# A change to a kernel

A Trainium2 kernel in raw Bass. Each change is traced through the code before it is run; then its result is given, and at the end why.

## The inputs

From the reference program:

~~~python
D_MODEL = 1024
BATCH = 1
SEQ = 1024
DEPTH = 2
D_MIX = D_MODEL
DN_HEADS = 4
DN_DK = 128
DN_DV = 128
DN_CONV = 4
DN_CHUNK = 64
DN_WIDTH = DN_HEADS * DN_DV
DN_KEY_WIDTH = DN_HEADS * DN_DK
GLA_HEADS = 4
GLA_DK = 64
GLA_DV = 128
GLA_GATE_RANK = 16
GLA_TAU = 16.0
GLA_CHUNK = 16
GLA_WIDTH = GLA_HEADS * GLA_DV
GLA_KEY_WIDTH = GLA_HEADS * GLA_DK
IN_SIZES = (DN_KEY_WIDTH, DN_KEY_WIDTH, DN_WIDTH,
            DN_WIDTH,
            DN_HEADS, DN_HEADS,
            GLA_KEY_WIDTH, GLA_KEY_WIDTH, GLA_WIDTH,
            GLA_WIDTH,
            GLA_GATE_RANK)
D_IN_PROJ = 3 * 512 + 512 + 4 + 4 + 256 + 256 + 512 + 512 + 16
DEEPNORM_ALPHA = (2.0 * DEPTH) ** 0.25
DEEPNORM_BETA = (8.0 * DEPTH) ** -0.25
NORM_EPS = 1e-6
GRID_W = 64
N_HEADS = 16
HEAD_DIM = D_MODEL // N_HEADS
NA_ROWS = 8
NA_COLS = 16
NA_QCOLS = NA_COLS
NA_KCOLS = 2 * NA_COLS
GQA_KV_HEADS = 4
GQA_GROUP = N_HEADS // GQA_KV_HEADS
Q_BLOCK = 128
ROPE_THETA = 10000.0
N_GROUPS = 4
TOP_K = 2
def setup_inputs(seed=0):
    out = dict(first_inputs(seed))
    for name, value in second_inputs(seed + 1).items():
        if name != "x":
            out[name + "_2"] = value
    return out
def setup_inputs(seed=0):
    import zlib
    import numpy as np
    out = dict(_drawn_inputs(seed))
    spreads = {}
    factors = {'gla_gate_b': 3.873,
     'dn_norm_g': 7.421,
     'gla_norm_g': 6.919,
     'ada_b_2': 4.082,
     'na_rpb_2': 8.0,
     'gqa_q_norm_2': 33.707,
     'gqa_k_norm_2': 28.215,
     'moe_b_group_2': 8.0,
     'moe_b_expert_2': 6.409}
    for name, (base, spread) in spreads.items():
        noise = np.random.default_rng([zlib.crc32(name.encode()), seed]).standard_normal(out[name].shape)
        drawn = base * np.exp(spread * noise) if base else spread * noise
        out[name] = __import__('jax').numpy.asarray(drawn.astype(out[name].dtype))
    for name, factor in factors.items():
        out[name] = (out[name] * factor).astype(out[name].dtype)
    return out
~~~

## The kernel

This version passes the check below. Parts that the changes do not touch are left out, as marked.

~~~python
import itertools
import numpy as np
import concourse.bass as bass
from concourse import mybir
F32 = mybir.dt.float32
I32 = mybir.dt.int32
ALU = mybir.AluOpType
ACT = mybir.ActivationFunctionType
AX = mybir.AxisListType
P = 128
SEQ = 1024
D = 1024
NT = SEQ // P
NK = D // P
HALF = 512
# ... lines 16 to 59 left out
        t[:, K_COLS + n * NA_KEY_COLS:K_COLS + (n + 1) * NA_KEY_COLS] = np.where((key >= first) & (key < first + 16), 0, NEG)
    key = i[:, :NA_KEY_ROWS]
    for n, first in enumerate((np.maximum(row - 4, 0), np.minimum(row, 4))):
        t[:, K_ROWS + n * NA_KEY_ROWS:K_ROWS + (n + 1) * NA_KEY_ROWS] = np.where((key >= first) & (key < first + 8), 0, NEG)
    return t
class Places:
    pass
# ... lines 67 to 73 stand in the diff
class Steps:
    def __init__(self, engine, semaphore):
        self.engine, self.semaphore, self.count = engine, semaphore, 0
    def settle(self, instruction):
        self.count += 1
        instruction.then_inc(self.semaphore, 1)
        self.engine.wait_ge(self.semaphore, self.count)
def make_memory(nc):
# ... lines 82 to 91 left out
    m.ps = nc.alloc_psum_tensor("ps", [P, 8, HALF], F32)
# ... lines 93 to 104 left out
def chunks(ap):
    return ap.rearrange("p (c n) -> p c n", n=P)
def spread(ap, n):
    return ap.unsqueeze(2).to_broadcast([ap.shape[0], ap.shape[1], n])
# ... lines 109 to 112 left out
def more_memory(nc, m):
# ... lines 114 to 122 left out
    m.conv, m.G_col, m.beta_col = sb("conv", [P, 52]), sb("G_col", [P, 4, NT]), sb("beta_col", [P, 4, NT])
    m.dn_g, m.gla_g, m.gate_b = m.conv[:, 48:49], m.conv[:, 49:50], m.conv[:, 50:52]
    m.cols, m.cols2 = sb("cols", [P, 64]), sb("cols2", [P, 64])
# ... lines 126 to 134 left out
    m.spare = sb("spare", [P, 3 * HALF + 2 * HD + 512])
    m.turned, m.rope_gain = m.spare[:, 0:3 * HALF], m.spare[:, 3 * HALF:]
    m.acc_dram = nc.dram_tensor("scratch_acc", [DEPTH, 6, P, D], F32, kind="Internal").ap()
    m.w_sums = sb("w_sums", [P, 2, HALF])
# ... lines 139 to 142 left out
    m.v_tok = sb("v_tok", [P, 2, NT * HD])
DELTA, GATED = "delta", "gated"
JOBS = [DELTA] * DN_HEADS + [GATED] * (GLA_HEADS // 2)
# ... lines 146 to 149 left out
DELTA_PIECES = (*products_of("kq", 0), *products_of("zv", 1)[:-1], ("sum_k0", 6), ("zv4", 7), ("sum_k1", 6),
                ("kk0", 7), ("kk1", 6), ("v_tok0", 7), ("v_tok1", 6), ("k_tok0", 7), ("k_tok1", 6), ("qk0", 7), ("qk1", 6))
FIRST_GATED_PIECES = (*products_of("kq", 0), ("gate0", 7), ("gate1", 6), *products_of("zz", 1), *products_of("vv", 0))
GATED_PIECES = (("gate0", 6), ("gate1", 7), *products_of("kq", 0), *products_of("zz", 1), *products_of("vv", 0))
PAIRS = {DELTA: ("kq", "zv"), GATED: ("kq", "zz", "vv")}
# ... lines 155 to 161 left out
MOD_SLOTS = {1: "mod0", 2: "mod1", 4: "part0", 6: "part1", "u": "part2", "a1": "part3", "a4": "part4", "a7": "part5"}
def begun_places(m):
    return {1: m.spare[:, 0:D], 2: m.spare[:, D:2 * D], 3: m.work[:, 10 * SEQ:11 * SEQ]}
def piece_places():
    place, used = {}, {6: 0, 7: 0}
    for job, kind in enumerate(JOBS):
        for name, bank in DELTA_PIECES if kind == DELTA else FIRST_GATED_PIECES if job == DN_HEADS else GATED_PIECES:
# ... lines 169 to 172 left out
    for _ in range(n):
# ... lines 174 to 178 left out
def halves(ap):
    return [ap[:, half * HALF:(half + 1) * HALF] for half in range(2)]
SUB = P // 2
def diagonal(ap, block):
    rows = slice(block * SUB, (block + 1) * SUB)
    return chunks(ap)[rows, :, rows]
# ... lines 185 to 189 left out
def hybrid_buffers(m):
# ... lines 191 to 193 left out
    part = lambda ap: [ap[:, n * HALF:(n + 1) * HALF] for n in range(2)]
    half_of = lambda k_half, token_half: [m.xT[:, k, token_half * HALF:(token_half + 1) * HALF]
# ... lines 196 to 200 left out
    b.x_low_whole, b.x_sum3_whole, b.x_low_k_whole, b.x_high_whole = (
        m.xT[:, k:k + NK // 2, at:at + HALF] for k, at in ((0, 0), (0, HALF), (NK // 2, 0), (NK // 2, HALF)))
    b.x_sum1_whole, b.x_sum2_whole = (m.mixT[:, n:n + 2, :].rearrange("p a (h n) -> p (a h) n", n=HALF) for n in (0, 2))
    b.x_sum4_pairs = [ap.rearrange("p (k n) -> p k n", n=HALF) for ap in (m.rows[:], m.spare[:, D:2 * D])]
# ... lines 205 to 208 left out
    b.LT, b.k_beta, b.v_beta = unit[4:7]
# ... lines 210 to 214 left out
    b.G_row, b.decay, b.beta_row, b.oT, b.root = unit[26:31]
    b.mod_w, b.mod_out = [unit[n] for n in (0, 1, 2, 3, 7, 9)], halves(unit[11])
    b.mod_bias = m.w_sums[0:N_MODS, :, :].rearrange("p a n -> p (a n)")
    b.ada_acc, b.ada_w = m.spare[:, 0:D], (m.v_tok[:].rearrange("p a n -> p (a n)"), unit[31])
# ... lines 219 to 234 left out
    b.k_dec_tok = m.v_tok[:].rearrange("p a n -> p (a n)")
    b.g_o = (unit[28], unit[29]), (unit[30], unit[31])
    b.g_root = (unit[30], unit[20]), (unit[4], unit[5])
    b.c_dec, b.e_last = [m.cols[:, 8 * n:8 * n + 8] for n in range(2)], [m.cols[:, 16 + 8 * n:24 + 8 * n] for n in range(2)]
    b.c_bg = m.cols2[:, 0:32].rearrange("p (h c) -> p h c", h=4)
    b.S, b.rT = m.state, (unit[20][64:64 + RANK, :], unit[31][64:64 + RANK, :])
    return b
def results_of(b, job, pair):
    first, second = {"kq": lambda: (b.raw[1], b.raw[0]) if JOBS[job] == DELTA else (b.g_q[job - DN_HEADS], b.g_k[job - DN_HEADS]),
                     "zv": lambda: (b.zT[job % 2], b.raw[2]), "zz": lambda: b.g_z[job - DN_HEADS],
# ... lines 245 to 255 stand in the diff
FIRST_GATED_DVE_SLOTS = {1: "kq6", 2: "kq7", 3: "gate1", 4: "zz6", 5: "zz7", 6: "zz3", "u": "zz4", "b2": "vv6", "b5": "vv5",
                         "b6": "vv7"}
POOL_SLOTS = {DELTA: {1: "difference", 3: "kq", 4: "zv_begun", 5: "beta", 6: "end"}, GATED: {3: "kq", 4: "zz_begun", 6: "zz"},
              None: {}}
GATED_POOL_SLOTS = {2: "kq", 3: "zz_begun", 5: "zz"}
def hybrid_stage(nc, m, l, a):
# ... lines 262 to 264 left out
    small_done, params_turned, act_small, dve_small, rows_stored = (s[f"signal_{n}"] for n in range(6, 11))
# ... lines 266 to 269 left out
    convolved, silued, squared, rooted, normed = (s[f"signal_{n}"] for n in range(20, 25))
    least, decayed = s["signal_25"], s["signal_26"]
    xt_first, first_turned, x_first = s["signal_28"], s["signal_29"], s["signal_30"]
    b_ready, t_ready, t_copied, p_ready, x_ready, inverted, x_turned, xt_ready = (s[f"signal_{n}"] for n in range(31, 39))
    w_ready, w_copied, u_ready, u_copied = s["signal_39"], s["signal_40"], s["signal_41"], s["signal_75"]
    s_done, ws_ready, vn_ready, s_ready, o_ready, o_copied = (s[f"signal_{n}"] for n in range(42, 48))
    o_squared, n_summed, n_read, n_root, mixed = (s[f"signal_{n}"] for n in range(48, 53))
    gate_abs, gate_exp, gate_sum, least_e, exp_ready, q_ready, k_ready, a_ready, a_taken, attn_clear = (
        s[f"signal_{n}"] for n in range(53, 63))
    kd_diff, kd_exp, kd_ready, kd_turned, kd_copied, g_scaled, g_done, ds_ready = (s[f"signal_{n}"] for n in range(63, 71))
    x_back, z_silued, c_ready, upper_ready = (s[f"signal_{n}"] for n in range(71, 75))
    mod_bias_loaded, mod_summed, mod_copied = (s[f"signal_{n}"] for n in range(76, 79))
    mod_stored = s["signal_79"], s["signal_80"]
    ada_loaded, ada_taken, acc_stored = (s["signal_81"], s["signal_82"]), s["signal_83"], s["signal_84"]
    part_ready, part_copied = s["signal_85"], s["signal_86"]
    q_squared, o_half_squared = s["signal_87"], s["signal_27"]
    first_constants, constants_loaded, c_loaded, c_silued, cleared = (s[f"signal_{n}"] for n in range(88, 93))
# ... lines 287 to 293 stand in the diff
    last_level = n_levels - 1
    norms_before = [min(job, DN_HEADS) + 2 * max(job - DN_HEADS, 0) for job in range(len(JOBS) + 1)]
    def kind_after(job):
        return JOBS[job + 1] if job + 1 < len(JOBS) else None
    def wait_filled(engine, job, name):
        bank, n = place[job, name]
        engine.wait_ge(filled[bank], n + 1)
        return m.ps[:, bank, :], freed[bank]
    def wait_freed(engine, job, name):
        bank, n = place[job, name]
# ... lines 304 to 308 left out
    with nc.Block() as block:
        @block.sync
        def _(sp):
# ... lines 312 to 370 left out
            for job, kind in enumerate(JOBS[1:], 1):
# ... lines 372 to 378 left out
                if kind == DELTA:
# ... lines 380 to 384 left out
                names = ("kq4", "kq4", "zv4", "zv4") if JOBS[before] == DELTA else ("kq4", "kq4", "zz4", "zz4", "vv4", "vv4")
# ... lines 386 to 393 left out
                if kind == DELTA:
# ... lines 395 to 425 left out
        def _(pe):
# ... lines 427 to 431 left out
            def product(job, pair, n):
# ... lines 433 to 443 left out
                for at in range(4):
                    for k in range(NK // 2) if pair == "vv" else (at,):
                        tokens, out = (slice(at * P, (at + 1) * P),) * 2 if pair == "vv" else (slice(0, HALF),) * 2
# ... lines 447 to 454 left out
                for n in PRODUCTS:
                    yield from product(job, pair, n)
            def sum_squares(job, name, src, half, count):
                bank = take_bank(job, f"sum_{name}{half}")
                pe.wait_ge(squared, count)
                pe.matmul(m.ps[:, bank, :], ones(m), halves(src)[half], start=True, stop=True).then_inc(filled[bank], 1)
            def inner_products(job, name, half, left, right):
# ... lines 462 to 467 stand in the diff
                last.then_inc(filled[bank], 1)
            def turn(job, name, half, src, ready, count):
                bank = take_bank(job, f"{name}{half}")
                pe.wait_ge(ready, count)
                for c in range(4):
                    at = slice(half * HALF + c * P, half * HALF + (c + 1) * P)
                    last = pe.transpose(m.ps[:, bank, c * P:(c + 1) * P], src[:, at], ident(m))
                last.then_inc(filled[bank], 1)
            def delta_prologue(job):
# ... lines 477 to 493 left out
                for half in range(2):
                    turn(job, "v_tok", half, b.vT, silued, 3 * (job + 1))
                    yield
                for half in range(2):
                    turn(job, "k_tok", half, b.kT, normed, job + 1)
                    yield
                for half in range(2):
                    inner_products(job, "qk", half, b.kT, b.qT)
                    yield
            def gate_products(job):
                pair = job - DN_HEADS
                for half in range(2):
                    bank = take_bank(job, f"gate{half}")
                    pe.wait_ge(r_loaded, 16 * (pair + 1))
                    pe.matmul(m.ps[:, bank, :], m.gate_w2[64:80, pair * P:(pair + 1) * P],
                              b.rT[pair][:, half * HALF:(half + 1) * HALF], start=True, stop=True).then_inc(filled[bank], 1)
# ... lines 510 to 518 left out
            def modulation():
                def sum_mods(pair):
# ... lines 521 to 526 left out
                    for n in range(4):
                        pe.matmul(outs[n], ident(m, N_MODS)[:, 2 * pair + n // 2:2 * pair + n // 2 + 1], halves(b.mod_bias)[n % 2],
# ... lines 529 to 531 left out
                    for n in range(4):
                        last = pe.matmul(outs[n], ones(m)[:, 0:1], halves(b.mod_w[2 * pair + n // 2])[n % 2], start=False, stop=True)
# ... lines 534 to 543 left out
                for n in range(2 * len(part_of)):
# ... lines 545 to 549 left out
                    for k in range(BEGUN_OUT):
                        last = pe.matmul(m.ps[:, 6 + half, :], m.mixT[:, k, t * P:(t + 1) * P],
                                         m.xT[:, k, half * HALF:(half + 1) * HALF], start=(k == 0), stop=(k == BEGUN_OUT - 1))
# ... lines 553 to 557 left out
            def prologue(job):
                if job >= len(JOBS):
                    return modulation()
                return delta_prologue(job) if JOBS[job] == DELTA else gated_prologue(job)
            def norm_sums(job):
                first = norms_before[job]
                for n, src in enumerate([b.root] if JOBS[job] == DELTA else b.g_root[job - DN_HEADS]):
                    pe.wait_ge(o_squared, first + n + 1)
                    for half in range(2):
                        last = pe.matmul(m.ps[:, 2 + 2 * n + half, :], ones(m), halves(src)[half], start=True, stop=True)
                    last.then_inc(n_summed, 1)
            def delta_body(j, work):
# ... lines 570 to 629 left out
                last.then_inc(u_ready, 1)
# ... lines 631 to 650 left out
            def gated_body(j, work):
# ... lines 652 to 658 left out
                for i in range(n_levels + 1):
# ... lines 660 to 662 left out
                    for half in range(2):
# ... lines 664 to 670 left out
                        for c in range(4):
                            at = slice(half * HALF + c * P, half * HALF + (c + 1) * P)
# ... lines 673 to 742 left out
            for j, kind in enumerate(JOBS):
                (delta_body if kind == DELTA else gated_body)(j, prologue(j + 1))
            def begin_output(half, slots):
                for k in slots:
                    pe.matmul(m.ps[:, half, :], m.mixT[:, k, 0:P], m.xT[:, k, half * HALF:(half + 1) * HALF],
# ... lines 748 to 756 left out
        def _(act):
            def silu_gate(j):
                for z in [b.zT[j % 2]] if JOBS[j] == DELTA else b.g_z[j - DN_HEADS]:
                    act.activation(z, z, ACT.Silu).then_inc(z_silued, 1)
            def evict(job, name, dst):
                src, free = wait_filled(act, job, name)
                act.copy(dst, src).then_inc(free, 1)
# ... lines 764 to 767 left out
            def first_tap(j, n, x):
# ... lines 769 to 771 left out
                act.activation(x, b.raw[n], ACT.Copy, scale=tap).then_inc(tapped, 1)
            def delta_prologue(j):
                take_first(j, "kq")
                yield "kq1"
# ... lines 776 to 781 left out
                for c in range(NT):
                    at = slice(c * P, (c + 1) * P)
                    last = act.activation(b.decay[:, at], b.G_row[:, at], ACT.Relu, bias=m.G_col[:, j, c:c + 1], scale=-1.0)
                last.then_inc(falls_ready, 1)
                act.wait_ge(falls_ready, j + 1)
                act.activation(b.decay, b.decay, ACT.Exp, scale=-1.0).then_inc(decayed, 1)
# ... lines 788 to 790 left out
                yield "decay"
                if j:
                    first_tap(j, 0, b.kT)
                yield "tap_k"
# ... lines 795 to 799 left out
                yield "zv1"
# ... lines 801 to 806 left out
                yield "silu_k"
# ... lines 808 to 811 left out
                yield "tap_v"
                act.preload_act_table_set("natural_log_exp_and_others")
                for half in range(2):
                    src, free = wait_filled(act, j, f"sum_k{half}")
                    act.activation(halves(b.root_k)[half], src, ACT.Ln, bias=m.eps6[:]).then_inc(free, 1)
                wait_freed(act, j, "sum_k1")
                act.activation(b.root_k, b.root_k, ACT.Exp, scale=-0.5).then_inc(rooted, 1)
                yield "root"
                act.wait_ge(convolved, 3 * j + 3)
# ... lines 821 to 826 stand in the diff
                act.wait_ge(gate_exp, 2 * g + 1)
                act.activation(b.gate_e, b.gate_e, ACT.Ln, bias=m.one[:]).then_inc(gate_exp, 1)
            def gated_prologue(j):
                g = j - DN_HEADS
                take_first(j, "kq")
                yield "kq1"
                take_second(j, "kq")
# ... lines 834 to 849 left out
            def modulation():
# ... lines 851 to 861 left out
                for n in range(2 * len(part_of)):
                    act.wait_ge(part_ready, n + 1)
                    act.copy(halves(part_of[n // 2 + 1])[n % 2], m.ps[:, 6 + n % 2, :]).then_inc(part_copied, 1)
# ... lines 865 to 869 left out
            def prologue(job):
                if job >= len(JOBS):
                    return modulation()
                return delta_prologue(job) if JOBS[job] == DELTA else gated_prologue(job)
            def norm_roots(job):
                first = norms_before[job]
                for n, r in enumerate([b.root] if JOBS[job] == DELTA else b.g_root[job - DN_HEADS]):
                    act.wait_ge(n_summed, first + n + 1)
                    eps = m.eps_q if JOBS[job] == DELTA else m.eps_gla
                    act.activation(r, banks(m, 2 + 2 * n), ACT.Ln, bias=eps[:], scale=1.0 / P).then_inc(n_read, 1)
                    act.wait_ge(n_read, first + n + 1)
                    act.activation(r, r, ACT.Exp, scale=-0.5).then_inc(n_root, 1)
            def wait_gate(j):
                for name in ("zv4",) if JOBS[j] == DELTA else ("zz3", "zz4"):
                    wait_freed(act, j, name)
            def delta_body(j, work):
                slot = FIRST_GATED_SLOTS if kind_after(j) == GATED else ACT_SLOTS[kind_after(j)]
                act.wait_ge(first_turned, j + 1)
                act.copy(b.X, banks(m, 4)).then_inc(x_first, 1)
                for n in range(1, n_levels):
                    if n == 1 and j:
                        act.wait_ge(o_squared, norms_before[j])
                    if n == 3:
                        if j:
                            act.wait_ge(mixed, norms_before[j])
                        act.activation(b.root, b.qT, ACT.Square, scale=1e-3 * DN_DK).then_inc(q_squared, 1)
                    act.wait_ge(t_ready, 2 * (last_level * j + n))
                    if n == last_level:
                        act.copy(chunks(b.T1)[HIGH, :, LOW], gathered_blocks(m, 0, HIGH)).then_inc(t_copied, 2)
# ... lines 899 to 917 left out
                for c in range(NT):
                    until(work, slot.get(f"a{c}"))
                    if c % 4 == 3:
                        act.wait_ge(o_ready, 2 * j + c // 4 + 1)
                        act.copy(halves(b.oT)[c // 4], m.ps[:, c // 4, :]).then_inc(o_copied, 1)
# ... lines 923 to 926 left out
            def gated_body(j, work):
                slot = ACT_SLOTS[kind_after(j)]
                g = j - DN_HEADS
                def exponential(n):
                    act.wait_ge(least_e, n_levels * g + n + 1)
                    act.activation(b.E[n % 2], b.E[n % 2], ACT.Abs).then_inc(size_ready, 1)
                    act.wait_ge(size_ready, n_levels * g + n + 1)
                    act.activation(b.E[n % 2], b.E[n % 2], ACT.Exp, scale=-1.0).then_inc(exp_ready, 1)
# ... lines 935 to 951 left out
                for c in range(NT):
                    until(work, slot.get(f"a{c}"))
                    if c % 4 == 3:
                        act.wait_ge(o_ready, 2 * j + c // 4 + 1)
                        for head in range(2):
                            act.copy(halves(b.g_o[g][head])[c // 4], m.ps[:, 4 * head + c // 4, :]).then_inc(o_copied, 1)
# ... lines 958 to 973 left out
            for n, (t, g) in enumerate(groups):
                if n % 2 == 1:
                    act.wait_ge(turned_x, n + 1)
                    act.copy(m.xT[:, 4 * g:4 * g + 4, t * P:(t + 1) * P], chunks(m.ps[:, n % 6, :])).then_inc(copied_x[1], 1)
            act.preload_act_table_set("natural_log_exp_and_others")
            act.wait_ge(small_done, 1)
            act.activation(b.beta_rows, m.ps[:, 0, 0:QUARTER], ACT.Exp, scale=-1.0).then_inc(act_small, 1)
# ... lines 981 to 990 left out
            act.activation(b.c_bg, m.G_col[:], ACT.Exp).then_inc(c_ready, 1)
# ... lines 992 to 997 left out
        def _(pool):
# ... lines 999 to 1002 left out
            def begin_weights(j, pair):
# ... lines 1004 to 1011 left out
                st.settle(pool.tensor_tensor(w["7"], w["3"], w["5"], ALU.subtract))
                st.settle(pool.tensor_tensor(w["5"], w["5"], w["1"], ALU.subtract))
# ... lines 1014 to 1021 left out
            def delta_prologue(j):
# ... lines 1023 to 1027 left out
                pool.tensor_tensor(b.c_dec[j % 2], chunks(b.G_row)[:, :, P - 1:P].rearrange("p c n -> p (c n)"), G_col,
# ... lines 1029 to 1036 left out
                pool.tensor_copy(b.e_last[j % 2], chunks(b.G_row)[:, :, P - 1:P].rearrange("p c n -> p (c n)"))
                pool.wait_ge(beta_loaded, 16 * (j + 1))
                st.settle(pool.tensor_tensor(b.beta_row, b.beta_row, b.decay, ALU.mult))
                yield "beta"
                pool.tensor_tensor(chunks(b.decay), chunks(b.decay), each_chunk(m.const[:, K_UPPER:K_UPPER + P]),
# ... lines 1042 to 1057 left out
            def prologue(job):
                if job >= len(JOBS):
                    return iter(())
                return delta_prologue(job) if JOBS[job] == DELTA else gated_prologue(job)
            def first_level(j):
                wait_freed(pool, j, "kk1")
                if j:
                    pool.wait_ge(u_ready, j)
                st.settle(pool.tensor_tensor(chunks(b.XT), chunks(b.LT), each_chunk(level_mask(0)), ALU.mult))
                pool.tensor_tensor(chunks(b.XT), each_chunk(ident(m)), chunks(b.XT), ALU.subtract).then_inc(xt_first, 1)
# ... lines 1068 to 1078 left out
            for j, kind in enumerate(JOBS):
                work = prologue(j + 1)
                if kind == DELTA:
                    slot = POOL_SLOTS[kind_after(j)]
                    for n in range(1, n_levels):
# ... lines 1084 to 1087 left out
                        if n < last_level:
                            pool.tensor_tensor(chunks(b.BT[n % 2]), chunks(b.LT), each_chunk(level_mask(n)),
# ... lines 1090 to 1093 left out
                    if kind_after(j) == DELTA:
# ... lines 1095 to 1105 left out
        def _(dve):
            st = Steps(dve, s["dve_step"])
            def convolve(j, n, x):
# ... lines 1109 to 1111 left out
                dve.wait_ge(tapped, 3 * j + n + 1)
                for back in (1, 2):
                    st.settle(dve.scalar_tensor_tensor(x[:, back:], b.raw[n][:, 0:SEQ - back], taps[3 - back], x[:, back:],
# ... lines 1115 to 1117 left out
            def add(j, pair, n):
# ... lines 1119 to 1123 left out
                src, free = wait_filled(dve, j, pair + n)
                to, of = {"6": (base, base), "5": (second_high, base), "7": (second_high, second_high), "3": (second_low, base),
                          "4": (base, base)}[n]
                dve.tensor_tensor(to, of, src, ALU.add).then_inc(free, 1)
                return pair + n
            def delta_prologue(j):
                par = j % 2
                beta_col = m.beta_col[:, j, :]
# ... lines 1132 to 1149 left out
                dve.wait_ge(decayed, 3 * (j + 1))
                dve.tensor_tensor(b.qg[par], b.qT, b.G_row, ALU.mult)
                yield "decay_q"
                dve.wait_ge(upper_ready, j + 1)
                if j:
                    dve.wait_ge(t_ready, 2 * last_level * j)
                for half in range(2):
# ... lines 1157 to 1174 stand in the diff
                for half in range(2):
                    src, free = wait_filled(dve, j, f"qk{half}")
                    dve.tensor_tensor(halves(b.attnT[par])[half], src, halves(b.decay)[half], ALU.mult).then_inc(free, 1)
                    yield f"qk{half}"
            def gate_sums(j):
                g = j - DN_HEADS
                for half in range(2):
                    src, free = wait_filled(dve, j, f"gate{half}")
                    dve.tensor_scalar(halves(b.gate_pos)[half], src, m.gate_b[:, g:g + 1], -1.0, ALU.add,
                                      ALU.mult).then_inc(free, 1)
# ... lines 1185 to 1189 left out
                st.settle(dve.tensor_scalar(b.gate_pos, b.gate_pos, 0.0, None, ALU.max))
                yield "gate"
            def running_gate(j):
                g = j - DN_HEADS
                dve.wait_ge(gate_exp, 2 * (g + 1))
                st.settle(dve.tensor_tensor(b.gate_pos, b.gate_pos, b.gate_e, ALU.add))
                st.settle(dve.tensor_scalar(b.gate_pos, b.gate_pos, -1.0 / 16.0, None, ALU.mult))
# ... lines 1197 to 1218 left out
            def prologue(job):
                if job >= len(JOBS):
                    return iter(())
                return delta_prologue(job) if JOBS[job] == DELTA else gated_prologue(job)
            def mix(job):
                first, g = norms_before[job], job - DN_HEADS
                parts = ([(b.oT, b.root, b.zT[job % 2], m.dn_g, job)] if JOBS[job] == DELTA else
                         [(b.g_o[g][n], b.g_root[g][n], b.g_z[g][n], m.gla_g, 4 + 2 * g + n) for n in range(2)])
                for n, (o, r, z, gain, slot) in enumerate(parts):
                    dve.wait_ge(n_root, first + n + 1)
                    dve.wait_ge(z_silued, first + n + 1)
                    st.settle(dve.scalar_tensor_tensor(o, o, gain[:], r, ALU.mult, ALU.mult))
                    dve.tensor_tensor(b.o_spilled[job % 2] if JOBS[job] == DELTA else m.mixT[:, slot, :], o, z,
                                      ALU.mult).then_inc(mixed, 1)
            def finish_squares(job):
                if job < DN_HEADS:
                    dve.wait_ge(q_squared, job + 1)
                    dve.wait_ge(o_half_squared, job + 1)
                    dve.tensor_tensor(b.root, b.root, b.o_square, ALU.add).then_inc(o_squared, 1)
# ... lines 1238 to 1250 left out
            def delta_body(j, work):
# ... lines 1252 to 1256 left out
                for n in range(1, n_levels):
# ... lines 1258 to 1263 left out
                    else:
                        x = chunks(b.XT)[LOW, :, HIGH]
# ... lines 1266 to 1273 left out
                dve.wait_ge(u_ready, j + 1)
# ... lines 1275 to 1291 left out
            def gated_body(j, work):
# ... lines 1293 to 1304 left out
                def take(i, half):
# ... lines 1306 to 1309 left out
                    for head in range(2):
                        if n >= 2:
                            dve.wait_ge(a_taken, 32 * g + 2 * (n - 2) + head + 1)
                        dve.copy_predicated(chunks(halves(b.attn[head])[half]), mask,
                                            chunks(m.ps[:, 2 * (n % 3) + head, :])).then_inc(a_taken, 1)
# ... lines 1315 to 1326 left out
                for i in range(n_levels + 1):
# ... lines 1328 to 1337 left out
                    if i == 4:
                        dve.tensor_tensor(chunks(b.k_dec), chunks(B)[:, :, P - 1:P].to_broadcast([P, NT, P]), chunks(B),
# ... lines 1340 to 1361 left out
            for n, (t, g) in enumerate(groups):
                if n % 2 == 0:
                    dve.wait_ge(turned_x, n + 1)
                    dve.tensor_copy(m.xT[:, 4 * g:4 * g + 4, t * P:(t + 1) * P], chunks(m.ps[:, n % 6, :])).then_inc(
# ... lines 1366 to 1379 left out
            st.settle(dve.tensor_scalar(b.pos_a, small, m.dt_bias[:], None, ALU.add))
            dve.scalar_tensor_tensor(b.abs_a, b.pos_a, -1.0, b.pos_a, ALU.mult, ALU.min).then_inc(dve_small, 1)
            dve.wait_ge(dve_small, 1)
            st.settle(dve.tensor_scalar(b.pos_a, b.pos_a, 0.0, None, ALU.max))
            st.settle(dve.tensor_scalar(b.beta_rows, b.beta_rows, 1.0, None, ALU.add))
# ... lines 1385 to 1389 left out
            st.settle(dve.tensor_tensor(b.g_rows, b.g_rows, b.pos_a, ALU.add))
            st.settle(dve.tensor_scalar(b.g_rows, b.g_rows, m.a_log[:], m.const[:, K_GATED:K_GATED + 1], ALU.mult, ALU.mult))
            for c in (slice(0, P), slice(P, 2 * P)):
                st.settle(dve.tensor_tensor_scan(b.rows[:, c], m.const[:, K_RESET:K_RESET + P], b.g_rows[:, c], 0.0, ALU.mult,
                                                 ALU.add))
            dve.scalar_tensor_tensor(b.rows, b.beta_rows, m.const[:, K_BETA:K_BETA + 1], b.rows, ALU.mult, ALU.add).then_inc(
                dve_small, 1)
            dve.wait_ge(params_turned, 1)
            st.settle(dve.tensor_copy(m.conv[:], m.ps[:, 2, 0:52]))
            until(first, "kq3")
            dve.wait_ge(columns_turned, 1)
            columns = m.ps[:, 3, 0:2 * P].rearrange("p (c j r) -> p r j c", c=2, j=4)
            dve.tensor_copy(m.beta_col[:].rearrange("p h (j c) -> p h j c", c=2), columns[:, ROW_BETA:ROW_A])
# ... lines 1403 to 1409 stand in the diff
                (delta_body if kind == DELTA else gated_body)(j, prologue(j + 1))
            mix(len(JOBS) - 1)
    end_stage(nc, m)
def load_rows(sp, rows, semaphore):
    for dst, src in rows:
        sp.dma_start(dst, src.partition_broadcast(P)).then_inc(semaphore, 16)
def load_out_weights(sp, m, w_out, semaphore):
# ... lines 1417 to 1419 left out
def out_stage(nc, m, ln_g, ln_b, eps, gate=None, modulate=None, x_store=None, background=None, begun=0):
# ... lines 1421 to 1424 left out
    (y_ready, y_gated, y_taken, stats_ready, var_ready, ln_ready, root_ready, centred, x_done, scaled, h_done, turned,
     copied, h_stored, x_stored, gate_ready) = (s[f"signal_{n}"] for n in range(16))
# ... lines 1427 to 1430 left out
    with nc.Block() as block:
# ... lines 1432 to 1441 left out
        def _(pe):
# ... lines 1443 to 1452 left out
            for n, t in enumerate(order):
# ... lines 1454 to 1456 left out
                for half in range(2):
                    for k in range(begun if t < BEGUN_TILES else 0, NK):
                        last = pe.matmul(m.ps[:, 2 * (n % 3) + half, :], m.mixT[:, k, t * P:(t + 1) * P],
                                         m.xT[:, k, half * HALF:(half + 1) * HALF],
# ... lines 1461 to 1467 left out
        def _(act):
            def copy_out(n):
                t = order[n]
                for half in range(2):
                    act.wait_ge(turned, 2 * n + half + 1)
                    act.copy(m.mixT[:, 4 * half:4 * half + 4, t * P:(t + 1) * P],
                             chunks(m.ps[:, 6 + half, :])).then_inc(copied, 1)
            act.preload_act_table_set("natural_log_exp_and_others")
            for n, t in enumerate(order):
                root = m.cols[:, t:t + 1]
                act.wait_ge(var_ready, n + 1)
                act.activation(root, m.moments[:, t, 1:2], ACT.Ln, bias=eps[:]).then_inc(ln_ready, 1)
                act.wait_ge(ln_ready, n + 1)
                act.activation(root, root, ACT.Exp, scale=-0.5).then_inc(root_ready, 1)
# ... lines 1482 to 1491 left out
        def _(dve):
# ... lines 1493 to 1497 left out
            for n, t in enumerate(order):
# ... lines 1499 to 1513 left out
                for half in range(2):
                    last = dve.bn_stats(m.stats[:, n % 2, half, :], x[:, half * HALF:(half + 1) * HALF])
# ... lines 1516 to 1524 left out
                dve.scalar_tensor_tensor(x, x, m.cols[:, t:t + 1], b_row, ALU.mult, ALU.add).then_inc(x_done, 1)
# ... lines 1526 to 1538 left out
def relative_bias(sp, m, a):
# ... lines 1540 to 1545 left out
    zeros = m.work[0:NA_COLS, 14 * SEQ + HALF:14 * SEQ + HALF + 12 * NA_KEY_COLS]
# ... lines 1547 to 1561 left out
def block_of(xT, token_half, k_half):
    return xT[:, k_half * NK // 2:(k_half + 1) * NK // 2, token_half * HALF:(token_half + 1) * HALF]
# ... lines 1564 to 1569 left out
def neighbourhood_stage(nc, m, a):
# ... lines 1571 to 1585 left out
    at = [8 * SEQ]
# ... lines 1587 to 1602 left out
    with nc.Block() as block:
# ... lines 1604 to 1755 left out
        def _(act):
            def evict(piece):
# ... lines 1758 to 1764 left out
                if j < 2:
                    act.copy(v[:, j * HALF:(j + 1) * HALF], src).then_inc(evicted, 1)
# ... lines 1767 to 1773 left out
            def scale_high(pair):
                act.wait_ge(added, len(DVE_READS) * (pair + 1))
                act.mul(q[pair % 2][:, HALF:], q[pair % 2][:, HALF:], -HD ** -0.5).then_inc(q_scaled, 1)
# ... lines 1777 to 1937 left out
    at, b = [0], Places()
# ... lines 1939 to 1959 left out
def grouped_query_stage(nc, m, a):
# ... lines 1961 to 1973 left out
    root = m.cols2[:, 32:32 + half_tiles * n_norm]
# ... lines 1975 to 1981 left out
    with nc.Block() as block:
# ... lines 1983 to 2085 left out
        def _(act):
            def evict(g, n):
# ... lines 2088 to 2105 left out
                else:
                    half, j = divmod(n - NT, 3) if g else FIRST_TURNS[n - NT]
                    dst = q[g % 2][j] if j < 2 else k2[g % 2]
                    act.copy(dst[:, half * HALF:(half + 1) * HALF], m.ps[:, first_bank(piece), :]).then_inc(evicted, 1)
            def take_root(g, half):
                act.wait_ge(summed, 2 * g + half + 1)
                roots = root_heads[:, :, QUERIES] if (g, half) == (0, 1) else root_heads
                act.activation(roots, roots, ACT.Ln, bias=m.eps6[:], scale=1.0 / HD).then_inc(s["signal_19"], 1)
                act.wait_ge(s["signal_19"], 2 * g + half + 1)
                act.activation(roots, roots, ACT.Exp, scale=-0.5).then_inc(rooted, 1)
            def take_key_root():
                act.wait_ge(k_summed, 1)
                roots = root_heads[:, :, KEY]
                act.activation(roots, roots, ACT.Ln, bias=m.eps6[:], scale=1.0 / HD).then_inc(k_ln, 1)
                act.wait_ge(k_ln, 1)
                act.activation(roots, roots, ACT.Exp, scale=-0.5).then_inc(k_rooted, 1)
# ... lines 2122 to 2165 left out
        def rotate(engine, st, g, half, of=slice(0, n_norm)):
# ... lines 2167 to 2308 left out
def out_route_stage(nc, m, l, a, ln_g, ln_b, gate, modulate, x_affine=None, begun=()):
# ... lines 2310 to 2316 left out
    early, late, last, sums = (["early", 0], ["late", 0], ["last", 0], ["sums", 0])
# ... lines 2318 to 2325 left out
    through, running = take(early, N_EXPERTS * NT), take(early, N_EXPERTS * NT)
# ... lines 2327 to 2332 left out
    hot, chosen_hot, both = take(late, pairs, N_EXPERTS), take(late, pairs, N_EXPERTS), take(late, N_EXPERTS * NT)
# ... lines 2334 to 2336 left out
    larger, before = take(late, N_EXPERTS, N_EXPERTS), take(early, N_EXPERTS)
# ... lines 2338 to 2341 left out
    compare, ids, earlier = larger[:, 0:OVERFLOW, :], take(sums, OVERFLOW), take(sums, P)
# ... lines 2343 to 2353 left out
    with nc.Block() as block:
# ... lines 2355 to 2443 left out
        def _(act):
            def copy_out(t):
                for half in range(2):
                    act.wait_ge(turned, 2 * t + half + 1)
                    act.copy(m.mixT[:, 4 * half:4 * half + 4, t * P:(t + 1) * P],
                             chunks(m.ps[:, 6 + half, :])).then_inc(copied, 1)
            act.preload_act_table_set("natural_log_exp_and_others")
            for t in range(NT):
                root = m.cols[:, t:t + 1]
                act.wait_ge(var_ready, t + 1)
                act.activation(root, m.moments[:, t, 1:2], ACT.Ln, bias=m.eps5[:]).then_inc(ln_ready, 1)
                act.wait_ge(ln_ready, t + 1)
                act.activation(root, root, ACT.Exp, scale=-0.5).then_inc(root_ready, 1)
# ... lines 2457 to 2471 left out
        def _(dve):
# ... lines 2473 to 2495 left out
            for t in range(NT):
# ... lines 2497 to 2519 left out
                dve.scalar_tensor_tensor(x, x, m.cols[:, t:t + 1], b_row, ALU.mult, ALU.add).then_inc(x_done, 1)
# ... lines 2521 to 2652 left out
    both = lambda v: v.rearrange("p (c k n) -> p c k n", c=2, n=D_EXPERT)
# ... lines 2654 to 2677 left out
    def strip_sums(bank, rows=slice(0, P)):
# ... lines 2679 to 2879 left out
def combine_stage(nc, m, l, out=None, first_weights=None):
# ... lines 2881 to 2885 left out
    ln_g, ln_b, shift, scale = [m.cols2[:, 8 * n:8 * n + 8] for n in range(4)]
# ... lines 2887 to 2892 left out
    with nc.Block() as block:
# ... lines 2894 to 2939 left out
        def _(act):
            def copy_out(pair):
                act.wait_ge(turned, 2 * pair + 2)
                act.wait_ge(columns_ready, 1)
                for k in range(ACT_TURNED):
                    dst, src = turned_out(k, pair)
                    act.activation(dst, src, ACT.Identity, bias=shift[:, k:k + 1],
                                   scale=scale[:, k:k + 1]).then_inc(copied_a, 1)
            def moments(t):
                act.wait_ge(x_mixed, t + 1)
                act.activation(scrap, m.x_tok[:, t, :], ACT.Copy, accum_out=x_sum[:, t:t + 1]).then_inc(x_summed, 1)
# ... lines 2951 to 2956 left out
            for t in range(NT):
                root = m.cols[:, t:t + 1]
                if out is None:
                    act.wait_ge(var_ready, t + 1)
                    act.activation(root, m.moments[:, t, 1:2], ACT.Ln, bias=m.eps5[:]).then_inc(ln_ready, 1)
                else:
                    moments(t)
                    act.activation(root, square_sum[:, t:t + 1], ACT.Ln, bias=m.eps5[:], scale=1.0 / D).then_inc(ln_ready, 1)
                act.wait_ge(ln_ready, t + 1)
                act.activation(root, root, ACT.Exp, scale=-0.5).then_inc(root_ready, 1)
                if out is None:
                    act.wait_ge(offset, t + 1)
                    act.activation(m.x_tok[:, t, :], m.x_tok[:, t, :], ACT.Identity, bias=m.cols[:, 8 + t:9 + t],
                                   scale=root).then_inc(normed, 1)
# ... lines 2971 to 2975 left out
        def _(dve):
# ... lines 2977 to 2992 left out
            def minus_mean(t):
                dve.wait_ge(x_summed, t + 1)
                dve.tensor_scalar(m.cols[:, 8 + t:9 + t], x_sum[:, t:t + 1], -1.0 / D, None, ALU.mult).then_inc(mean_ready, 1)
                dve.wait_ge(mean_ready, t + 1)
            def finish(t):
                x = m.x_tok[:, t, :]
                dve.wait_ge(x_squared, t + 1)
                dve.scalar_tensor_tensor(x, x, m.cols[:, 8 + t:9 + t], g_row, ALU.add, ALU.mult).then_inc(centred, 1)
                dve.wait_ge(centred, t + 1)
                dve.wait_ge(root_ready, t + 1)
                dve.scalar_tensor_tensor(x, x, m.cols[:, t:t + 1], b_row, ALU.mult, ALU.add).then_inc(x_done, 1)
            def copy_out(pair):
                dve.wait_ge(turned, 2 * pair + 2)
                for k in range(ACT_TURNED, NK):
                    dst, src = turned_out(k, pair)
                    dve.tensor_scalar(dst, src, scale[:, k:k + 1], shift[:, k:k + 1], ALU.mult, ALU.add).then_inc(copied_b, 1)
# ... lines 3009 to 3076 left out
~~~

## The check

Each version is built for the chip and then run in the instruction-level simulator with its race detector on. The run must end, and the outputs must be finite and agree with the reference within bounds. A version can fail by a data race, a semaphore race, a deadlock, NaN or inf, wrong values, a read of memory that it has not written, or a refusal by the build. The simulator fills memory that was never written with NaN and refuses most reads of bytes that still belong to an earlier tile. The race detector takes semaphore waits and drains, with what follows from them, as order. Queue order serves between TensorE's matmuls and transposes, except in the row-tile case below; on another engine it does not order a compute instruction's write after an earlier compute instruction's read, whatever the distance. It also counts as data races, when nothing orders them, two engines on one PSUM bank and 32-partition quadrant, reads included; two matmuls from different row tiles of one tiling mode into one bank and quadrant; and two Pool instructions in which different Q7 cores both read or both write the same 16 partitions, the cores being counted from each operand's start partition. A wait on an engine's compute instruction covers its earlier compute instructions. Most reads of SBUF or PSUM bytes last written under another tensor's name are refused, padding included.

## Change 1, to the kernel above

~~~diff
--- before.py
+++ after.py
@@ -67,7 +67,7 @@
 SEMAPHORES = (
     ["loaded_a", "loaded_b", "loaded_c", "loaded_d", "loaded_e", "loaded_f", "stored", "prefetched",
      "pe_done", "act_done", "dve_done", "pool_done", "act_step", "dve_step", "pool_step"]
-    + [f"signal_{n}" for n in range(103)])
+    + [f"signal_{n}" for n in range(105)])
 def end_stage(nc, m):
     nc.gpsimd.sem_clear(m.sem_range)
     nc.all_engine_barrier()
@@ -245,11 +245,11 @@
                      "vv": lambda: b.g_v[job - DN_HEADS]}[pair]()
     return halves(first), halves(second)
 GAPS = {DELTA: (2, 5, 4, 1, 4, 1, 1), GATED: (2, 5, 4, 1, 5, 2, 1), None: (0, 0, 0, 0, 0, 0, 0)}
-ACT_SLOTS = {None: MOD_SLOTS, DELTA: {1: "kq1", 2: "decay", 3: "tap_k", 4: "zv1", 5: "silu_k", 6: "tap_v", "u": "root", "a0": "v"},
+ACT_SLOTS = {None: MOD_SLOTS, DELTA: {1: "kq1", 2: "decay", 3: "tap_k", 4: "zv1", 5: "silu_k", 6: "tap_v", "u": "root", "a0": "v", "a3": "v_tok1", "a4": "k_tok0", "a5": "k_tok1"},
              GATED: {1: "kq2", 2: "gate", 4: "zz1", 5: "zz2", "u": "vv1", "a1": "vv2"}}
 FIRST_GATED_SLOTS = {1: "kq1", 2: "kq2", 4: "zz1", 5: "zz2", "a1": "vv1", "a4": "vv2"}
 DVE_SLOTS = {DELTA: {1: "kq6", 2: "kq7", 3: "kq3", "m3": "k", 4: "zv6", 5: "zv5", "m5": "zv3", 6: "v", "b0": "norm_k",
-                     "b1": "decay_q", "a2": "kk0", "b2": "kk1", "a3": "v_tok0", "b3": "v_tok1", "a4": "k_tok0", "b4": "k_tok1",
+                     "b1": "decay_q", "a2": "kk0", "b2": "kk1", "a4": "k_tok0", "b4": "k_tok1",
                      "a5": "qk0", "b5": "qk1"},
              GATED: {0: "gate1", 1: "kq6", 2: "kq7", 3: "kq4", 4: "zz6", 5: "zz5", 6: "zz3", 7: "zz4", "a0": "vv6", "a1": "vv5",
                      "a2": "vv7", "a4": "vv3"}, None: {}}
@@ -287,7 +287,7 @@
     x_loaded = s["signal_93"], s["signal_94"]
     x_sums_ready, x_rest_ready, w_sums_ready, r_loaded = (s[f"signal_{n}"] for n in range(95, 99))
     o_stored, o_back = s["signal_99"], s["loaded_f"]
-    falls_ready, tapped, size_ready = (s[f"signal_{n}"] for n in range(100, 103))
+    falls_ready, tapped, size_ready, beta_taken, scales_ready = (s[f"signal_{n}"] for n in range(100, 105))
     part_of = begun_places(m)
     groups = [(t, g) for t in range(NT) for g in range(2)] if l == 0 else []
     n_levels = len(LEVELS)
@@ -462,6 +462,8 @@
                 bank = take_bank(job, f"{name}{half}")
                 pe.wait_ge(silued, 3 * job + 2)
                 pe.wait_ge(normed, job + 1)
+                if name == "qk":
+                    pe.wait_ge(beta_taken, 2 * job + half + 1)
                 for c in range(4):
                     at = slice(half * HALF + c * P, half * HALF + (c + 1) * P)
                     last = pe.matmul(m.ps[:, bank, c * P:(c + 1) * P], left[:, at], right[:, at], start=True, stop=True)
@@ -821,6 +823,25 @@
                 act.activation(b.vT, b.vT, ACT.Silu).then_inc(silued, 1)
                 act.preload_act_table_set("natural_log_exp_and_others")
                 yield "v"
+                if j:
+                    act.wait_ge(u_ready, j)
+                for half in range(2):
+                    src, free = wait_filled(act, j, f"v_tok{half}")
+                    for c in range(4):
+                        at = slice(half * HALF + c * P, half * HALF + (c + 1) * P)
+                        last = act.activation(b.v_beta[:, at], src[:, c * P:(c + 1) * P], ACT.Copy,
+                                              scale=m.beta_col[:, j, 4 * half + c:4 * half + c + 1])
+                    last.then_inc(free, 1)
+                    yield f"v_tok{half}"
+                act.wait_ge(scales_ready, 1)
+                for half in range(2):
+                    src, _ = wait_filled(act, j, f"k_tok{half}")
+                    for c in range(4):
+                        at = slice(half * HALF + c * P, half * HALF + (c + 1) * P)
+                        last = act.activation(b.k_beta[:, at], src[:, c * P:(c + 1) * P], ACT.Copy,
+                                              scale=b.c_bg[:, j, 4 * half + c:4 * half + c + 1])
+                    last.then_inc(beta_taken, 1)
+                    yield f"k_tok{half}"
             def soft_gate(g):
                 act.wait_ge(gate_abs, g + 1)
                 act.activation(b.gate_e, b.gate_e, ACT.Exp).then_inc(gate_exp, 1)
@@ -1157,18 +1178,9 @@
                     src, free = wait_filled(dve, j, f"kk{half}")
                     dve.tensor_tensor(halves(b.LT)[half], src, halves(b.beta_row)[half], ALU.mult).then_inc(free, 1)
                     yield f"kk{half}"
-                if j:
-                    dve.wait_ge(u_ready, j)
-                for half in range(2):
-                    cols = slice(4 * half, 4 * half + 4)
-                    src, free = wait_filled(dve, j, f"v_tok{half}")
-                    dve.tensor_tensor(chunks(halves(b.v_beta)[half]), chunks(src), spread(beta_col[:, cols], P),
-                                      ALU.mult).then_inc(free, 1)
-                    yield f"v_tok{half}"
                 for half in range(2):
                     cols = slice(4 * half, 4 * half + 4)
                     src, free = wait_filled(dve, j, f"k_tok{half}")
-                    dve.tensor_tensor(chunks(halves(b.k_beta)[half]), chunks(src), spread(b.c_bg[:, j, cols], P), ALU.mult)
                     dve.tensor_tensor(chunks(halves(b.k_decay[par])[half]), chunks(src), spread(b.c_dec[par][:, cols], P),
                                       ALU.mult).then_inc(free, 1)
                     yield f"k_tok{half}"
@@ -1403,7 +1415,7 @@
             st.settle(dve.tensor_copy(m.G_col[:].rearrange("p h (j c) -> p h j c", c=2), columns[:, ROW_A:ROW_A + DN_HEADS]))
             dve.sem_inc(columns_ready, 1)
             dve.wait_ge(c_ready, 1)
-            st.settle(dve.tensor_tensor(b.c_bg, b.c_bg, m.beta_col[:], ALU.mult))
+            dve.tensor_tensor(b.c_bg, b.c_bg, m.beta_col[:], ALU.mult).then_inc(scales_ready, 1)
             for _ in first:
                 pass
             for j, kind in enumerate(JOBS):
~~~

### Trace

1. The hunks, in order.
 (a) `SEMAPHORES`: 103 to 105 signals.
 (b) `ACT_SLOTS[DELTA]` gains `"a3": "v_tok1"`, `"a4": "k_tok0"`, `"a5": "k_tok1"`.
 (c) `DVE_SLOTS[DELTA]` loses `"a3": "v_tok0"`, `"b3": "v_tok1"`.
 (d) Names `beta_taken` (signal_103) and `scales_ready` (signal_104).
 (e) `inner_products` on TensorE: a wait on `beta_taken` for `qk`; banks 7 and 6.
 (f) ScalarE `delta_prologue`: eight scaled copies of `v_tok` into `b.v_beta`, eight of `k_tok` into `b.k_beta`; scales from `m.beta_col`, `b.c_bg`.
 (g) VectorE `delta_prologue`: the `v_tok` loop and the `k_beta` product go; `k_decay` stays.
 (h) Set-up: the `c_bg` product increments `scales_ready` instead of being settled.

2. Hunks (a) and (d). `range(105)` gives signal_0 to signal_104, and `range(100, 105)` unpacks to five names on the left. With 15 named semaphores the list is 120 long, under the 256 on the core, of which some are reserved. Nothing printed uses signal_103 or signal_104 elsewhere. Closed.

3. Hunk (h): can dropping the settle upset the count in `Steps`? `count` rises only inside `settle`, so later waits still match their own increments. Does a later VectorE line read `b.c_bg`? The only printed VectorE reader was the deleted `spread(b.c_bg[:, j, cols], P)`. The new reader is ScalarE, after `act.wait_ge(scales_ready, 1)`. `scales_ready` is incremented once in the stage and waited for at 1, so it stays satisfied for jobs 1 to 3. The exponential into `b.c_bg` precedes it through `c_ready`. Closed.

4. `m.beta_col` on ScalarE: VectorE writes it with an unsettled `tensor_copy`, then settles the copy into `G_col`, then runs `dve.sem_inc(columns_ready, 1)`. The settling wait on a VectorE instruction covers the earlier ones. ScalarE already reads `m.G_col` in `decay` and in the `c_bg` exponential; its wait on `columns_ready` is in lines left out. Independently, every `v_tok` on ScalarE follows `wait_filled`, and `v_tok0` in bank 7 can be filled only after VectorE freed `kk0`, which VectorE issues later than the settled copies. Closed.

5. Operand legality of (f): a source of `[128, 128]` fp32 in PSUM, a destination in SBUF, and a `[128, 1]` scale. The Trainium skill's ScalarE page allows scale as a per-partition pointer operand and allows PSUM operands. Index `4 * half + c` runs 0 to 3, then 4 to 7, within `NT` = 8. `src[:, c * P:(c + 1) * P]` stays inside 512 columns. Each chunk of 128 tokens gets its own column, the same product as `spread` formed. Values agree.

6. `v_tok` for j = 0: TensorE fills bank 7 (`v_tok0`) and bank 6 (`v_tok1`). ScalarE waits for each, writes four chunks, and `last.then_inc(free, 1)` adds one to the bank's `freed`, as VectorE did once per half. The increment is on the fourth instruction; a wait on it covers the earlier three. No VectorE line reads these pieces any longer. The write over the previous `v_beta` is held by `act.wait_ge(u_ready, j)`. Closed.

7. Can these waits form a cycle? In body j, ScalarE at chunk 3 runs `until(work, "v_tok1")` before waiting for `o_ready`. It needs `v_tok1` filled, which needs `kk1` freed by VectorE at `"b2"`. At chunk 4 it needs `k_tok0`, filled once `v_tok0` is freed; at chunk 5, `k_tok1`. TensorE meets `pe.wait_ge(beta_taken, 2 * job + 1)` only for `qk0`, after both `k_tok` turns in `DELTA_PIECES` order. ScalarE's `k_tok0` needs the chunk 3 copy to `b.oT` first, hence `o_ready` from chunk 3. Whether TensorE issues `qk0` after that point depends on slot lines left out. For job 0, `scales_ready` needs `c_ready` from line 990, and the position of the full drain of ScalarE's first prologue is left out. Nothing printed closes a cycle.

8. `beta_taken` counts: job 0 gives 1 and 2, job 1 gives 3 and 4, job 3 gives 7 and 8. The waits are `2 * job + half + 1`: 1, 2, then 3, 4, up to 7, 8. They match. Only the `qk` name takes the wait, so `kk` calls are untouched.

9. Refilling banks: `qk0` overwrites bank 7 after `k_tok0`. `freed[7]` now reports only VectorE's `k_decay` read; ScalarE's read is covered by `beta_taken` before the first matmul. So no write lands under a pending read. Since `beta_taken` is waited for on TensorE, later TensorE work also comes after `k_beta` is complete. Closed.

10. That leaves two readers of one bank. For `k_tok0`, both engines do `wait_filled(..., "k_tok0")` on bank 7 at the same count. VectorE then runs `dve.tensor_tensor(chunks(halves(b.k_decay[par])[half]), chunks(src), ...)` and ScalarE runs four `act.activation(b.k_beta[:, at], src[:, c * P:(c + 1) * P], ...)`. Question: does anything order these reads? The previous code had both products on VectorE, so the bank had one reader.

11. From ScalarE to VectorE: ScalarE's completion is told by `beta_taken`, and its only printed waiter is TensorE before `qk`. VectorE does not wait for `beta_taken` before `k_decay`. Its `filled[6]` wait for `k_tok1` implies `v_tok1` was freed by ScalarE, which comes before ScalarE's `k_tok0` read and so does not order it. Among the waits of VectorE's `delta_prologue`, the first that follows from `beta_taken` is the one for `qk0` filled, after `k_decay` has been issued for both halves.

12. From VectorE to ScalarE: ScalarE waits for `scales_ready` at 1, long past, and then for `filled`. It does not wait for `freed[7]` after `k_tok0`; its `k_tok` loop even discards that semaphore with `src, _`. The `k_tok1` wait follows from `v_tok1` being freed, not from the `k_decay` read of `k_tok0`. So neither direction is ordered, for bank 7 or for bank 6. This holds in job 0 and in jobs 1 to 3; slots place issue only and give no cross-engine order.

13. Does it matter that both only read? The Trainium skill's PSUM page says two engines on one bank and quadrant at once raise `PSUM_COLLISION`, with a ScalarE read against a VectorE read included. The check counts it likewise. Both reads cover all 128 partitions, so all four quadrants overlap.

14. Forecast: the unordered ScalarE and VectorE reads of `k_tok0` in bank 7 should be reported already in job 0's prologue. That pair is visible in full in the printed lines and is unordered on every schedule. A deadlock through left-out slot lines is only a remote possibility, and the arithmetic, counts and other hazards closed.

Verdict before the run: it fails with a data race (chance of passing: 4 in 100).

### Result

The version failed with a data race.

~~~text
PsumBankConflict: PSUM bank conflict (core 0): Activation READ(ps) and the earlier DVE READ(ps) both use PSUM bank 7, partitions 0-31, and nothing orders them: the earlier instruction is DVE instruction #55 and engine Activation is only synchronized with DVE instructions through #54.
Prior Instruction I-4333 : DVE TensorTensor wait:S[signal_17]>=10 out=[dt.float32@sb_work_set+9216:[[20480, 128], [1, 512]]] in=[dt.float32@ps_set+3584:[[4096, 128], [1, 512]], dt.float32@sb_cols_set:[[64, 128], [1, 4], [0, 128]]] op=AluOpType.mult  update:S[signal_19]++1
Current Instruction I-3310 : ACT Activation wait:S[signal_17]>=10 out=[dt.float32@sb_work_set+5120:[[20480, 128], [1, 128]]] in=[dt.float32@ps_set+3584:[[4096, 128], [1, 128]], 0, dt.float32@sb_cols2_set:[[64, 128], [1, 1]], 0] func=ActivationFunctionType.Copy 
~~~

## Trying a fix

Steps 10 to 13 found this fault: the `k_decay` product is DVE #55, I-4333, and Activation I-3310 knows DVE only through #54. Both wait for signal_17 at 10. With the two bank readers on different engines, a repair must order them; a ScalarE wait on the `k_tok` release uses I-4333's own increment of signal_19.

~~~diff
--- before.py
+++ after.py
@@ -837,4 +837,5 @@
                 for half in range(2):
                     src, _ = wait_filled(act, j, f"k_tok{half}")
+                    wait_freed(act, j, f"k_tok{half}")
                     for c in range(4):
                         at = slice(half * HALF + c * P, half * HALF + (c + 1) * P)
~~~

`wait_freed` puts each ScalarE `k_tok` read after VectorE's `k_decay` read of the same bank, in both halves and all delta jobs. `beta_taken` still keeps `qk` from refilling early, so the wanted release count cannot be overtaken. VectorE's `k_tok` work needs only `v_tok` from ScalarE, which comes earlier, so no cycle shows. The remaining risk is a slot order in left-out lines around chunks 3 to 5, or a fault hidden behind the first. Chance of passing: 84 in 100.

The patched version passed the check.

The run confirms the order in the simulator; it was not run on a chip. The patch cures the fault and gives up only the overlap of the two `k_tok` reads. TensorE's `beta_taken` wait is still needed, since ScalarE now reads last. The forecast's "needs only `v_tok` from ScalarE" is false: the VectorE generator also has `dve.wait_ge(decayed, 3 * (j + 1))`, which stands earlier too. The slot order remained a guess beforehand.

## Why change 1 failed

The deciding rule is in the message and on the Trainium skill's PSUM page: two engines on one bank and quadrant conflict when nothing orders their accesses, reads included. Before the change both `k_tok` products ran on VectorE, so one engine read the bank. That page measures ScalarE reads against VectorE reads raising `PSUM_COLLISION` with mostly wrong data, so on a chip the values read would be at risk whenever the reads overlap. Chip: not run.

The trace in hindsight. Steps 10 to 13 decided it, and the message confirms step 14's job 0 and `k_tok0`.

One slip: step 7's "`c_ready` from line 990" is wrong, since 990 is the last line left out; the `c_bg` exponential is the printed line after it, 991. No conclusion depends on it.

Step 7's open doubt about a cycle rested on left-out slot lines. The failing run stopped at the conflict; the patched version keeps the slots and the `beta_taken` wait, adds a wait on ScalarE, and shows no deadlock. Step 12's "jobs 1 to 3" also leans on partly left-out bodies; the message shows job 0 only.

To carry over. When an access to a PSUM bank moves to another engine, check that a wait, or a chain of waits through other engines, orders it against every access of the other engines to the same bank and 32-partition quadrant, reads included. A wait that only guards the bank's refill does not order two readers of the bank.
